# A change to a kernel

A Trainium2 kernel in raw Bass. Each change is traced through the code before it is run; then its result is given, and at the end why.

## The inputs

From the reference program:

~~~python
D_MODEL = 1024
BATCH = 1
SEQ = 256
DEPTH = 1
HEAD_DIM = 64
N_HEADS_TOTAL = D_MODEL // HEAD_DIM
N_HEADS_MOBA = N_HEADS_TOTAL // 2
N_HEADS_SWA = N_HEADS_TOTAL - N_HEADS_MOBA
N_KV_SWA = 2
GQA_GROUP = N_HEADS_SWA // N_KV_SWA
MIX_WIDTH = N_HEADS_TOTAL * HEAD_DIM
MOBA_BLOCK = 256
MOBA_TOPK = 3
MOBA_QCHUNK = 16
SWA_WINDOW = 128
N_BUCKETS = 32
MAX_DISTANCE = 128
D_FF = 4 * D_MODEL
EPS = 1e-6
W_A = N_HEADS_MOBA * HEAD_DIM
W_QB = N_HEADS_SWA * HEAD_DIM
W_KVB = N_KV_SWA * HEAD_DIM
D_IN = 3 * W_A + W_QB + 2 * W_KVB
MLSTM_HEADS = 4
MLSTM_DH = 128
MLSTM_W = MLSTM_HEADS * MLSTM_DH
MLSTM_CHUNK = 128
CONV_W = 5
N_MGATES = 4 * MLSTM_HEADS
DIFF_HEADS = 4
DIFF_DH = 64
DIFF_DV = 2 * DIFF_DH
DIFF_QK_W = DIFF_HEADS * 2 * DIFF_DH
DIFF_W = DIFF_HEADS * DIFF_DV
Q_BLOCK = 128
OFF_MQ = 0
OFF_MK = OFF_MQ + MLSTM_W
OFF_MV = OFF_MK + MLSTM_W
OFF_MO = OFF_MV + MLSTM_W
OFF_MG = OFF_MO + MLSTM_W
OFF_DQ = OFF_MG + N_MGATES
OFF_DK = OFF_DQ + DIFF_QK_W
N_BRANCH = 2
def setup_inputs(seed=0):
    out = dict(first_inputs(seed))
    for name, value in second_inputs(seed + 1).items():
        if name != "x":
            out[name + "_2"] = value
    return out
def setup_inputs(seed=0):
    import zlib
    import numpy as np
    out = dict(_drawn_inputs(seed))
    spreads = {}
    factors = {'sinks': 6.57,
     'b1': 4.704,
     'b2': 8.0,
     'norm_mix_g_2': 6.773,
     'conv_b_2': 8.0,
     'mlstm_norm_g_2': 8.0,
     'diff_lam_2': 5.033,
     'diff_norm_g_2': 8.0,
     'norm_ffn_g_2': 8.0,
     'norm_f_g_2': 5.704}
    for name, (base, spread) in spreads.items():
        noise = np.random.default_rng([zlib.crc32(name.encode()), seed]).standard_normal(out[name].shape)
        drawn = base * np.exp(spread * noise) if base else spread * noise
        out[name] = __import__('jax').numpy.asarray(drawn.astype(out[name].dtype))
    for name, factor in factors.items():
        out[name] = (out[name] * factor).astype(out[name].dtype)
    return out
~~~

## The kernel

This version passes the check below. Parts that the changes do not touch are left out, as marked.

~~~python
from contextlib import ExitStack
import math
import numpy as np
import concourse.bass as bass
from concourse import mybir
ALU = mybir.AluOpType
ACT = mybir.ActivationFunctionType
AX_X = mybir.AxisListType.X
F32 = mybir.dt.float32
BF16 = mybir.dt.bfloat16
F32R = mybir.dt.float32r
P = 128
S = 256
D = 1024
# ... lines 15 to 32 left out
SLOT = 2048
# ... lines 34 to 36 left out
UNIT = 4 * SLOT
BUFFERS = 5
FILL = (3, 4, 0, 1, 2)
UNITS_EACH = 6
# ... lines 41 to 49 left out
G_GATES2 = G_MIX2 + N_MIX2
G_UP = G_GATES2 + N_GATES2
# ... lines 52 to 62 left out
C_IDENT = 0
C_SLOTROW = C_IDENT + P
C_KEEPF = C_SLOTROW + CAP
C_KEEPB = C_KEEPF + S
C_DIST = C_KEEPB + S
C_ONEHOT = C_DIST + NT * S
C_MASK = C_ONEHOT + 384
C_END = C_MASK + 384
A_GAIN, A_BADA, A_B1, A_ROWS = 0, 32, 80, 112
B_CONVW, B_CONVB, B_NMIX, B_NFFN, B_MLN, B_DNG, B_ROWS = 0, 40, 48, 56, 64, 68, 69
def shape_constants():
    c = np.zeros((P, C_END), np.float32)
    p = np.arange(P)
    c[:, C_IDENT:C_IDENT + P] = np.eye(P)
    c[:, C_SLOTROW:C_SLOTROW + CAP] = 1 + np.arange(CAP)
    lower = np.where(p[None, :] <= p[:, None], BIG, -BIG)
    c[:, C_KEEPF:C_KEEPF + P] = BIG
    c[:, C_KEEPF + P:C_KEEPF + S] = lower
    c[:, C_KEEPB:C_KEEPB + P] = lower.T
    c[:, C_KEEPB + P:C_KEEPB + S] = BIG
    for t in range(NT):
        c[:, C_DIST + t * S:C_DIST + (t + 1) * S] = np.abs(t * P + p[:, None] - np.arange(S)[None, :])
    dist = S - 1 - np.arange(383)
    n = np.maximum(dist, 0)
    half = BUCKETS // 2
    large = half + (np.log(np.maximum(n, 1).astype(np.float32) / half) / math.log(128 / half) * half).astype(np.int32)
    bucket = np.where(n < half, n, np.minimum(large, BUCKETS - 1))
    c[bucket, C_ONEHOT + np.arange(383)] = 1.0
    c[:8, C_MASK:C_MASK + 383] = np.where(dist < 0, MASKED, 0.0)
    c[8:16, C_MASK:C_MASK + 383] = np.where((dist < 0) | (dist >= 128), MASKED, 0.0)
    return c
def build_program(nc, A, out, bias_scratch):
    with ExitStack() as ctx:
        def sb(name, shape, dt=F32):
            return ctx.enter_context(nc.sbuf_tensor(name, shape, dt))
        def sems(text):
            return [ctx.enter_context(nc.semaphore(n)) for n in text.split()]
# ... lines 100 to 105 stand in the diff
        hR = nc.alloc_sbuf_tensor_at("hR", [P, 2, KD, S], F32R, offset=ring_at + 4 * (RING_P + 4) * SLOT)
        fR = nc.alloc_sbuf_tensor_at("fR", [P, 2, 2 * MLP_HALF, S], F32R, offset=arena_at)
        expert_ring = nc.alloc_sbuf_tensor_at("expert_ring", [P, BUFFERS, UNIT], F32, offset=ring_at)
        const = sb("const", [P, C_END])
        const_at = nc.sbuf_base - 4 * C_END
        ident = const[:, C_IDENT:C_IDENT + P]
        slotrow = const[:, C_SLOTROW:C_SLOTROW + CAP]
        keepf = const[:, C_KEEPF:C_KEEPF + S]
        keepb = const[:, C_KEEPB:C_KEEPB + S]
        dist = const[:, C_DIST:C_DIST + NT * S]
        onehot = const[0:BUCKETS, C_ONEHOT:C_ONEHOT + 384]
        maskrow = const[0:HEADS, C_MASK:C_MASK + 384]
        xres = sb("xres", [P, NT, D])
        xres_at = nc.sbuf_base - 4 * NT * D
        hT = sb("hT", [P, KD, S])
        hT_at = nc.sbuf_base - 4 * KD * S
        ybuf = sb("ybuf", [P, NT, D])
        work = sb("work", [P, NT, D])
        cols = sb("cols", [P, A_ROWS + B_ROWS])
        colA = cols[:, 0:A_ROWS]
        colB = cols[:, A_ROWS:A_ROWS + B_ROWS]
        ones = sb("ones", [P, P])
        stats = sb("stats", [P, 7, 6])
        eps = sb("eps", [P, 1])
        foreseen = sb("foreseen", [P, 1])
        half_sq = sb("half_sq", [P, NT, 4])
# ... lines 132 to 138 stand in the diff
        fold = sb("fold", [P, 2, KD])
        sinkbc = sb("sinkbc", [P, 8])
        relb = sb("relb", [BUCKETS, HEADS])
        router = sb("router", [P, KD, EXPERTS])
        gain_rows = sb("gain_rows", [P, KD])
        lam = sb("lam", [P, 8])
        mgate = sb("mgate", [P, KD, 16])
        bmg = sb("bmg", [100, 1])
        def view(at, *shape):
            n = int(np.prod(shape))
            assert at + n <= ARENA, (at, shape)
            v = arena[:, at:at + n]
            if len(shape) == 2:
                v = v.rearrange("p (a b) -> p a b", a=shape[0])
            if len(shape) == 3:
                v = v.rearrange("p (a b c) -> p a b c", a=shape[0], b=shape[1])
            return v
        rowsA, rowsB = view(0, P)[0:A_ROWS, :], view(P, P)[0:B_ROWS, :]
        qkT = view(0, 14, S)
        v1 = view(3584, NT, 640)
        biasm = view(4864, HEADS, 384)
        square = view(8192, 2, 512)
        logits = view(11008, 2, 384)
        relu = view(11008, 2, 512)
        G1 = view(12032, D)
        G2 = view(13056, D)
        b2bc = view(14080, D)
        att_s = view(15104, HEADS, 8)
        modrow = view(15232, 3, 512)
        probs = work[:, 0, 0:768].rearrange("p (b n) -> p b n", b=2)
        probsT = work[:, 1, 0:768].rearrange("p (b n) -> p b n", b=2)
        zpad = view(0, 8, S + 4)
        expo = view(0, 2, 1024)
        qkc = view(2080, 8, S)
# ... lines 173 to 185 left out
        mixin = ybuf
        xeT = nc.alloc_sbuf_tensor_at("xeT", [P, 2, KD, GROUP * CAP], F32, offset=hT_at)
        sel = [nc.alloc_sbuf_tensor_at("sel0", [P, EXPERTS, CAP], F32, offset=arena_at + 4 * 16384),
               nc.alloc_sbuf_tensor_at("sel1", [P, EXPERTS, CAP], F32, offset=crep_at)]
        weighted = nc.alloc_sbuf_tensor_at("weighted", [P, 2, NT, 4, CAP], F32, offset=const_at + 4 * C_KEEPF)
        top_rows = nc.alloc_sbuf_tensor_at("top_rows", [P, 3, S], F32, offset=const_at + 4 * C_ONEHOT)
# ... lines 192 to 198 left out
        gfinal = ybuf[:, 0, :]
        expert_rows = nc.alloc_sbuf_tensor_at("expert_rows", [P, 4, 512], F32, offset=xres_at)
        silu, hid, ye = expert_rows[:, 0, :], expert_rows[:, 1, :], expert_rows[:, 3, :]
        hidT = expert_rows[:, 2, :].rearrange("p (c j t) -> p c j t", c=4, j=4)
        PS = ctx.enter_context(nc.psum_tensor("PS", [P, 8, 512], F32))
        sums = PS[:, 4:8, :].rearrange("p (t b) n -> p t (b n)", t=NT)
        loaded = [ctx.enter_context(nc.semaphore(f"loaded{i}")) for i in range(RING_P)]
        unit_loaded = [ctx.enter_context(nc.semaphore(f"unit_loaded{i}")) for i in range(BUFFERS)]
        second_loaded = [ctx.enter_context(nc.semaphore(f"second_loaded{i}")) for i in range(BUFFERS)]
        slot_rounded, slot_split_dve, slot_split_pool = sems("slot_rounded slot_split_dve slot_split_pool")
        (slots_used, ident_in, consts_in, c_in, x_in, rows_in, rows_in_pool, late_in, mg_in, ones_set, cols_turned, cols_set, bias_rows, bias_row_set,
         bias_stored, bias_in, bias_copied, c_acted, crep_set, bg_in, gfinal_in) = sems(
            "slots_used ident_in consts_in c_in x_in rows_in rows_in_pool late_in mg_in ones_set cols_turned cols_set bias_rows bias_row_set "
            "bias_stored bias_in bias_copied c_acted crep_set bg_in gfinal_in")
        modrow_set, mod_turned, modcol_set, folded, g_spread, g_ready = sems(
            "modrow_set mod_turned modcol_set folded g_spread g_ready")
        dve_chain, act_chain, pool_chain = sems("dve_chain act_chain pool_chain")
        win_out = sems("win_out_dve win_out_act")
        kswap_in, = sems("kswap_in")
        scored, logit_set, negmax_set, exp_set, probs_set, probs_turned, probsT_set, weighed = sems(
            "scored logit_set negmax_set exp_set probs_set probs_turned probsT_set weighed")
        wout_first, y1_gained = sems("wout_first y1_gained")
        w1_relu, w1_out, w2_done, half_squared, half_biased, y2_gained, x1_set, x2_set = sems("w1_relu w1_out w2_done half_squared half_biased y2_gained x1_set x2_set")
        mix_out = sems("mix_out_dve mix_out_act")
        (gate_rows, gate_rows_set, gate_ln, gate_m, gate_em, gate_cols, gate_cols_set, pads_set, wg_set,
         bmg_set, conv_set, qk_set, lam_dots, lam_exps, lam_set) = sems(
            "gate_rows gate_rows_set gate_ln gate_m gate_em gate_cols gate_cols_set pads_set wg_set "
            "bmg_set conv_set qk_set lam_dots lam_exps lam_set")
        (unit_scored, unit_read, unit_arg, unit_exp, unit_comb, unit_turned, unit_T, unit_out, raw_set,
         gates_out) = sems(
            "unit_scored unit_read unit_arg unit_exp unit_comb unit_turned unit_T unit_out raw_set gates_out")
        osig_set, gsig_set, var2_set, root2_set, factors2_set, diff_normed, mixed = sems(
            "osig_set gsig_set var2_set root2_set factors2_set diff_normed mixed")
        (logit16, negmax16, exp16, aff_set, aff_rows, best_set, left_set, taken_set, rank_set, rank_cols, sel_set, sel_rest_set,
         weighted_set, seeded, gathered, xe_out) = sems(
            "logit16 negmax16 exp16 aff_set aff_rows best_set left_set taken_set rank_set rank_cols sel_set sel_rest_set "
# ... lines 235 to 241 stand in the diff
            if n in (POST1, N2, POST2, N3):
                return 2 * (n - (n in (N2, N3))) + 2 * t + (n in (N2, N3)) + 1
            return 2 * n + t + 1
        normed, turned = sems("normed turned")
        placed = sems("placed_dve placed_act")
        act_rounded, act_split = sems("act_rounded act_split")
        att_rounded, att_split, ff_split = sems("att_rounded att_split ff_split")
        T1, T2, T3, TBRANCH, T4 = range(5)
        TMIXED = 4
        def slot(g):
            return ring[:, (g + 3) % RING_P, :]
        def arrived(eng, g):
            eng.wait_ge(loaded[g % RING_P], 16 * (g // RING_P + 1))
        def used(g):
            return g + 1
        def pieces(g):
            at = SLOT // 4 if g in BY_POOL else SLOT // 2
            return slice(0, at), slice(at, SLOT)
        def halves(g, part):
            return wR[:, SPLIT.index(g) % 2, part, :]
        def split_done(eng, g):
            by, sem = (BY_POOL, slot_split_pool) if g in BY_POOL else (BY_DVE, slot_split_dve)
            eng.wait_ge(sem, 2 * (by.index(g) + 1))
        def round_slot(eng, g):
            n = SPLIT.index(g)
            arrived(eng, g)
            if n >= 2:
                eng.wait_ge(slots_used, used(SPLIT[n - 2]))
            for piece in pieces(g):
                nc.scalar.activation(halves(g, 0)[:, piece], slot(g)[:, piece], ACT.Copy).then_inc(slot_rounded, 1)
        def residue_slot(eng, by, g):
            n = SPLIT.index(g)
            sem = slot_split_pool if g in BY_POOL else slot_split_dve
            arrived(eng, g)
            for i, piece in enumerate(pieces(g)):
                eng.wait_ge(slot_rounded, 2 * n + i + 1)
                by.tensor_tensor(halves(g, 1)[:, piece], slot(g)[:, piece], halves(g, 0)[:, piece], ALU.subtract)\
                    .then_inc(sem, 1)
        def after(g, k=2):
            return SPLIT[SPLIT.index(g) + k]
# ... lines 282 to 288 stand in the diff
            def __init__(self, eng, sem):
                self.eng, self.sem, self.n = eng, sem, 0
            def __call__(self, instruction):
                self.n += 1
                instruction.then_inc(self.sem, 1)
                self.eng.wait_ge(self.sem, self.n)
        def qk_chunks(chunk):
            v = qkT[:, chunk:chunk + 2, :].rearrange("p m (t s) -> p (m t) s", t=NT)
            return v if chunk in (4, 6) else v[:, :, ::-1]
        def by_rows(w):
            return w.rearrange("(k p) n -> p k n", p=P)
        w_in, w_out, w_ada = by_rows(A["w_in"][0]), by_rows(A["w_out"][0]), A["w_ada"][0]
        w1, w2 = by_rows(A["w1"][0]), by_rows(A["w2"][0])
        w_in2, w_out2 = by_rows(A["w_in_2"][0]), by_rows(A["w_out_2"][0])
        up_a, up_b = by_rows(A["w_up_a_2"][0]), by_rows(A["w_up_b_2"][0])
        def k8(g):
            return slot(g).rearrange("p (k n) -> p k n", k=KD)
        loads = []
        ada_rows = w_ada.rearrange("(p k) n -> k p n", p=P)
        for k in range(8):
            loads.append((slot, ada_rows[k, :, 0:SLOT]))
        for i in range(N_WIN):
            loads.append((k8, w_in[:, :, 256 * i:256 * (i + 1)]))
        for r in (1, 2):
            for k in range(8):
                loads.append((slot, ada_rows[k, :, r * SLOT:(r + 1) * SLOT]))
        for i in range(N_WOUT):
            loads.append((k8, w_out[:, :, 256 * i:256 * (i + 1)]))
        for half in range(2):
            for i in range(half * MLP_HALF, (half + 1) * MLP_HALF):
                loads.append((k8, w1[:, :, 256 * i:256 * (i + 1)]))
            for i in range(half * MLP_HALF, (half + 1) * MLP_HALF):
                loads.append((lambda g: slot(g).rearrange("p (k n) -> p k n", k=2), w2[:, 2 * i:2 * i + 2, :]))
        mix_cols = [256 * i for i in range(6)] + [DIFF0 + 256 * i for i in range(6)] + [1536, 1792]
        gate_cols0 = DIFF0 + 3 * MW
        for c in mix_cols + [gate_cols0 + 256 * i for i in range(N_GATES2)]:
            loads.append((k8, w_in2[:, :, c:c + 256]))
        for half in range(2):
            for w in (up_a, up_b):
                loads.append((lambda g: slot(g).rearrange("p (k n) -> p k n", k=4), w[:, :, 512 * half:512 * half + 512]))
        for i in range(N_WOUT2):
            loads.append((k8, w_out2[:, :, 256 * i:256 * (i + 1)]))
        assert len(loads) == PRELUDE
        block = ctx.enter_context(nc.Block())
# ... lines 333 to 339 stand in the diff
                    else:
# ... lines 341 to 359 stand in the diff
                for half, sem in enumerate((unit_loaded[b], second_loaded[b])):
                    if half == 1 and u >= BUFFERS:
                        sp.wait_ge(pairs_used, 2 * (u - BUFFERS) + 2)
                    sp.dma_start(expert_ring[:, FILL[b], half * UNIT // 2:(half + 1) * UNIT // 2],
                                 down[e, 2 * (kind - 4) + half]).then_inc(sem, 16)
            for t in range(NT):
                for half in range(2):
                    c = slice(512 * half, 512 * (half + 1))
                    sp.wait_ge(final_set, 2 * t + half + 1)
                    sp.dma_start(out[0, t * P:(t + 1) * P, c], work[:, t, c]).then_inc(out_stored, 16)
            sp.wait_ge(out_stored, 16 * 2 * NT)
        @block.tensor
        def _(pe):
            def turn(out_, in_, n=P):
                return nc.tensor.transpose(out_, in_, ident[0:n, 0:n])
            def product(o, weights, tokens, still, start, stop, onto=False):
                first, second = (weights, tokens) if still == "weights" else (tokens, weights)
                nc.tensor.matmul(o, first[0], second[0], start=start, stop=False, skip_group_check=onto)
                nc.tensor.matmul(o, first[0], second[1], start=False, stop=False, skip_group_check=onto)
                return nc.tensor.matmul(o, first[1], second[0], start=False, stop=stop, skip_group_check=onto)
            def parts(g, k):
                split_done(pe, g)
                return [halves(g, part).rearrange("p (k n) -> p k n", k=k) for part in range(2)]
            def channels_out(o, w, cols, acts, ks):
                for n, (kw, ka) in enumerate(ks):
                    mm = product(o, [x[:, kw, cols] for x in w], [acts[:, part, ka, :] for part in range(2)], "weights",
                                 n == 0, n == len(ks) - 1)
                return mm
            def tokens_out(o, w, cols, t, onto=False):
                for k in range(KD):
                    mm = product(o, [x[:, k, cols] for x in w], [hR[:, part, k, t * P:(t + 1) * P] for part in range(2)],
                                 "tokens", k == 0 and not onto, k == KD - 1, onto)
                return mm
            ALL_K = [(k, k) for k in range(KD)]
# ... lines 394 to 413 left out
            def turn_tile(n, src, base, t):
                pe.wait_ge(normed, 2 * n + t + 1)
                if n == TBRANCH:
# ... lines 417 to 437 left out
            for k in range(8):
                ada(G_ADA0 + k, k, 2)
                if k == 2:
                    pe.wait_ge(ident_in, 16)
                    turn_tiles(T1, work, 4)
# ... lines 443 to 448 left out
            pe.wait_ge(act_split, 2 * T1 + 2)
            for i in range(N_WIN):
# ... lines 451 to 459 left out
                elif i < 8:
# ... lines 461 to 539 left out
            turn_tile(T2, work, 2, 0)
# ... lines 541 to 547 left out
            turn_tile(T2, work, 2, 1)
# ... lines 549 to 552 left out
            pe.wait_ge(act_split, 2 * T2 + 2)
# ... lines 554 to 579 left out
            for t in range(NT):
                turn_tile(T3, work, 0, t)
# ... lines 582 to 594 left out
            pe.wait_ge(act_split, 2 * T3 + 2)
            for i in range(N_MIX2):
                if i >= 4:
                    pe.wait_ge(mix_out[i % 2], (i - 4) // 2 + 1)
                if G_MIX2 + i in RAW:
                    continue
# ... lines 601 to 655 left out
            for u in range(2 * MH + 1):
# ... lines 657 to 660 left out
                if u < 2 * MH:
                    if u >= 2:
                        pe.wait_ge(gates_out, u - 1)
                    weights_still(G_GATES2 + u, 6 + u % 2)
                if u >= 1:
                    unit_values(u - 1)
            turn_tiles(TBRANCH, work, 0)
            pe.wait_ge(act_split, 2 * TBRANCH + 2)
# ... lines 669 to 685 left out
            pe.wait_ge(act_split, 2 * TMIXED + 2)
# ... lines 687 to 690 left out
            wout2(3, 0).then_inc(wout2_first, 1)
            wout2(2, 1).then_inc(slots_used, 1)
            wout2(3, 1).then_inc(slots_used, 1)
            for t in range(NT):
                turn_tile(T4, work, 0, t)
# ... lines 696 to 714 left out
            def gather(group):
# ... lines 716 to 719 left out
                for k in range(KD):
                    o = PS[:, 2 + k // 4, (k % 4) * P:(k % 4 + 1) * P]
                    for t in range(NT):
                        mm = nc.tensor.matmul(o, work[:, t, k::KD], sel[t][:, GROUP * group:GROUP * (group + 1), :]
# ... lines 724 to 726 left out
            def unit_arrived(u, half):
                if half == 0:
                    pe.wait_ge(unit_loaded[u % BUFFERS], first_of(u))
                elif halved(u):
                    pe.wait_ge(second_loaded[u % BUFFERS], second_of(u))
            gather(0)
            for e in range(EXPERTS):
                own = slice(CAP * (e % GROUP), CAP * (e % GROUP + 1))
                for kind in range(4):
                    if e % GROUP == 0 and kind < 2:
                        pe.wait_ge(xe_out, 2 * (e // GROUP) + kind + 1)
                    u = UNITS_EACH * e + kind
                    for r in range(4):
                        if r % 2 == 0:
                            unit_arrived(u, r // 2)
                        k = 4 * (kind % 2) + r
                        w = expert_ring[:, FILL[u % BUFFERS], r * SLOT:(r + 1) * SLOT]
                        for j in range(4):
                            mm = nc.tensor.matmul(PS[32 * j:32 * j + 32, kind // 2, :], xeT[:, e // GROUP % 2, k, own],
                                                  w[:, 512 * j:512 * (j + 1)], start=(k == 0), stop=(k == KD - 1),
                                                  tile_position=(0, 32 * j))
                        if r % 2 == 1:
                            mm.then_inc(pairs_used, 1)
                if e % GROUP == GROUP - 1 and e + 1 < EXPERTS:
                    gather(e // GROUP + 1)
                    pe.wait_ge(xe_out, 2 * (e // GROUP + 2))
                pe.wait_ge(hid_set, e + 1)
                for c in range(4):
                    mm = turn(PS[:, 2, c * P:(c + 1) * P], hid[:, c::4])
                mm.then_inc(hid_turned, 1)
                pe.wait_ge(weighted_set, e + 1)
                for t in range(NT):
                    mm = turn(PS[:, 0, t * P:(t + 1) * P], weighted[:, e % 2, t, :, :].rearrange("p q c -> p (q c)"))
                mm.then_inc(selx_turned, 1)
# ... lines 761 to 774 stand in the diff
                pe.wait_ge(ye_set, e + 1)
                for t in range(NT):
                    for half in range(2):
                        mm = nc.tensor.matmul(PS[:, 4 + 2 * t + half, :], selx[64 * half:64 * half + 64, t * P:(t + 1) * P],
                                              ye[64 * half:64 * half + 64, :], start=False, stop=False,
                                              skip_group_check=True, tile_position=(64 * half, 0))
                    mm.then_inc((scattered_first, scattered)[t], 1)
        @block.vector
        def _(dve):
            V = nc.vector
            then = Chain(dve, dve_chain)
            def factor(n, t):
                dve.wait_ge(root_set, root_of(n, t))
                then(V.reciprocal(stats[:, n, 4 + t:5 + t], stats[:, n, 2 + t:3 + t]))
                return stats[:, n, 4 + t:5 + t]
            def norm_tile(n, t, src=xres):
                V.tensor_scalar(work[:, t, :], src[:, t, :], factor(n, t), None, ALU.mult).then_inc(normed, 1)
            def norm(n, src=xres):
                for t in range(NT):
                    norm_tile(n, t, src)
            def place_tile(n, base, dst, scale, shift, t):
                dve.wait_ge(turned, 4 * n + 2 * t + 1)
                for k in range(4):
                    o, i = dst[:, k, t * P:(t + 1) * P], PS[:, base + 2 * t, k * P:(k + 1) * P]
                    if shift is None:
                        last = V.tensor_scalar(o, i, scale(k), None, ALU.mult)
                    else:
                        last = V.tensor_scalar(o, i, scale(k), shift(k), ALU.mult, ALU.add)
                last.then_inc(placed[0], 1)
            def place(n, base, dst, scale, shift):
                for t in range(NT):
                    place_tile(n, base, dst, scale, shift, t)
            def residue_tile(n, src, t):
                tile = slice(t * P, (t + 1) * P)
                dve.wait_ge(act_rounded, 2 * n + t + 1)
                V.tensor_tensor(hR[:, 1, :, tile], src[:, :, tile], hR[:, 0, :, tile], ALU.subtract).then_inc(act_split, 1)
# ... lines 811 to 843 left out
            for i in range(N_WIN):
# ... lines 845 to 850 left out
                if i % 2:
                    continue
# ... lines 853 to 915 left out
            def spread_gain(n, bank):
                half = slice(512 * (n % 2), 512 * (n % 2) + 512)
                G, bg = (G1, G2)[n // 2], ybuf[:, n // 2, half]
# ... lines 919 to 930 left out
            V.tensor_tensor(ybuf[:, :, first], PS[:, 4:6, :], G1[:, first].unsqueeze(1).to_broadcast([P, NT, 512]), ALU.mult)\
                .then_inc(y1_gained, 1)
            def first_sum(t):
                dve.wait_ge(squared, root_of(POST1, t))
                V.tensor_tensor(ybuf[:, t, 512:D], PS[:, t, :], G1[:, 512:D], ALU.mult).then_inc(y1_gained, 1)
                r = factor(POST1, t)
                dve.wait_ge(y1_gained, t + 2)
                V.scalar_tensor_tensor(xres[:, t, :], ybuf[:, t, :], r, xres[:, t, :], ALU.mult, ALU.add).then_inc(x1_set, 1)
# ... lines 939 to 969 left out
            def second_sum(t):
                for c in range(2):
# ... lines 972 to 976 left out
                    V.tensor_tensor(work[:, t, half], PS[:, 4 + 2 * t + c, :], G2[:, half], ALU.mult).then_inc(y2_gained, 1)
                r = factor(POST2, t)
                dve.wait_ge(y2_gained, 2 * t + 2)
                V.scalar_tensor_tensor(xres[:, t, :], work[:, t, :], r, xres[:, t, :], ALU.mult, ALU.add).then_inc(x2_set, 1)
# ... lines 981 to 1018 left out
            for i in range(N_MIX2):
# ... lines 1020 to 1024 left out
                if i % 2:
                    continue
# ... lines 1027 to 1033 left out
                elif i == 4:
                    last = V.tensor_copy(vo[:, :, 0:256], tokens_)
                elif i < 10:
                    last = V.tensor_copy(dqk[:, 2 * (i - 6):2 * (i - 6) + 2, :], turned_)
                elif i == 10:
# ... lines 1039 to 1110 left out
            def unit_stats(u):
                dve.wait_ge(raw_set, u + 1)
                for t in range(NT):
                    last = V.bn_stats(bn6[:, 8 * t + u, :], work[:, t, u * P:(u + 1) * P])
# ... lines 1115 to 1118 left out
            for u in range(2 * MH + 1):
# ... lines 1120 to 1123 left out
                elif u < 2 * MH:
# ... lines 1125 to 1127 left out
                if u >= 1:
                    dve.wait_ge(unit_out, u)
                    V.tensor_copy(work[:, :, (u - 1) * P:u * P], PS[:, 5, 0:S].rearrange("p (t n) -> p t n", t=NT))\
# ... lines 1131 to 1143 left out
            for t in range(NT):
                for u in range(MH):
                    n = 8 * t + u
                    w = work[:, t, u * P:(u + 1) * P]
                    last = V.tensor_scalar(w, w, mv[:, n, 0:1], bn6[:, n, 3:4], ALU.subtract, ALU.mult)
                then(last)
                V.tensor_tensor(work[:, t, 0:MW], work[:, t, 0:MW], vo[:, t, MW:2 * MW], ALU.mult).then_inc(normed, 1)
            mixT = mixin[:, :, :].rearrange("p t d -> p (t d)").rearrange("p (k s) -> p k s", k=KD)
            place(TBRANCH, 0, mixT,
                  lambda k: colB[:, B_MLN + k:B_MLN + k + 1] if k < MH else colB[:, B_DNG:B_DNG + 1], None)
            residue_act(TBRANCH, mixT)
# ... lines 1155 to 1157 left out
            for half in range(2):
                for br in range(2):
                    if half == 0:
                        residue_slot(dve, V, G_UP + 2 + br)
                    elif br == 0:
# ... lines 1163 to 1167 left out
                    dst = (hflat[:, 1024 * half:1024 * (half + 1)], work[:, half, :])[br]
                    last = V.tensor_tensor(dst, ps, gate, ALU.mult)
                then(last)
                V.tensor_tensor(hflat[:, 1024 * half:1024 * (half + 1)], hflat[:, 1024 * half:1024 * (half + 1)],
                                work[:, half, :], ALU.add).then_inc(mixed, 1)
            for half in range(2):
                ks = slice(4 * half, 4 * half + 4)
                dve.wait_ge(act_rounded, 2 * TMIXED + half + 1)
                V.tensor_tensor(hR[:, 1, ks, :], hT[:, ks, :], hR[:, 0, ks, :], ALU.subtract).then_inc(act_split, 1)
            for i in range(1, N_WOUT2):
                residue_slot(dve, V, G_WOUT2 + i)
            for t in range(NT):
                norm_tile(N4, t, sums)
# ... lines 1181 to 1223 left out
            for e in range(EXPERTS):
# ... lines 1225 to 1229 left out
                dve.wait_ge(pairs_used, 2 * (UNITS_EACH * e + 4))
# ... lines 1231 to 1237 left out
            for t in range(NT):
                last_x = PS[:, 4 + 2 * t:6 + 2 * t, :].rearrange("p b n -> p (b n)")
                r = factor(NLAST, t)
                for c in (slice(0, 512), slice(512, D)):
                    V.scalar_tensor_tensor(work[:, t, c], last_x[:, c], r, gfinal[:, c], ALU.mult, ALU.mult)\
                        .then_inc(final_set, 1)
        @block.scalar
        def _(act):
# ... lines 1246 to 1248 left out
            act.dma_start(ccol[:, :], A["c"][0].rearrange("(p k) -> p k", p=P)).then_inc(c_in, 16)
            act.dma_start(const[:, 0:P], A["shape_constants"][:, 0:P]).then_inc(ident_in, 16)
            for at, n, name in ((B_CONVB, 8, "conv_b_2"), (B_NMIX, 8, "norm_mix_g_2"),
                                (B_NFFN, 8, "norm_ffn_g_2"), (B_MLN, 4, "mlstm_norm_g_2"), (B_DNG, 1, "diff_norm_g_2")):
                act.dma_start(rowsB[at:at + n, :], A[name][0].rearrange("(c p) -> c p", p=P)).then_inc(rows_in, 16)
            def everywhere(row, n):
                return bass.AP(row.tensor, row.offset, [[0, P], [1, n]])
            def late_loads():
                act.dma_start(relb[:, :], A["rel_bias"]).then_inc(consts_in, 16)
                act.dma_start(const[:, P:C_END], A["shape_constants"][:, P:C_END]).then_inc(consts_in, 16)
                act.dma_start(sinkbc[:, :], everywhere(A["sinks"], 8)).then_inc(late_in, 16)
                act.dma_start(lambc[:, :, :].rearrange("p a d -> p (a d)"), everywhere(A["diff_lam_2"], 256))\
                    .then_inc(late_in, 16)
                act.dma_start(router[:, :, :], A["w_router_2"][0].rearrange("(k p) e -> p k e", p=P)).then_inc(late_in, 16)
                act.dma_start(gain_rows[:, :], A["norm_ffn_g_2"][0].rearrange("(p k) -> p k", p=P)).then_inc(late_in, 16)
                act.dma_start(mgate[:, :, :], w_in2[:, :, GATE0:GATE0 + 16]).then_inc(mg_in, 16)
                act.wait_ge(bmg_set, 1)
                for part, at in ((0, 0), (64, 4), (32, 8), (96, 12)):
                    act.dma_start(bmg[part:part + 4, :], A["b_mgate_2"][0, at:at + 4]
                                  .rearrange("(a b) -> a b", b=1)).then_inc(mg_in, 16)
                act.dma_start(b2bc, everywhere(A["b2"], D)).then_inc(late_in, 16)
                act.dma_start(G1, everywhere(A["norm_gains"][0, 1], D)).then_inc(late_in, 16)
                act.dma_start(G2, everywhere(A["norm_gains"][0, 3], D)).then_inc(late_in, 16)
            def root(n, t, src, junk):
                N.activation(junk[:, t, :], src[:, t, :], ACT.Square, accum_out=stats[:, n, t:t + 1]).then_inc(squared, 1)
                act.wait_ge(squared, root_of(n, t))
                N.activation(stats[:, n, 2 + t:3 + t], stats[:, n, t:t + 1], ACT.Sqrt, scale=1.0 / D, bias=eps[:, :])\
                    .then_inc(root_set, 1)
            def half_square(n, t, src):
                at = 2 * (n == POST2)
                N.activation((work if n == POST1 else ybuf)[:, t, 0:512], src, ACT.Square, accum_out=half_sq[:, t, at:at + 1]).then_inc(half_squared, 1)
# ... lines 1280 to 1282 left out
            def root_rest(n, t, src):
                at = 2 * (n == POST2)
                N.activation((work if n == POST1 else ybuf)[:, t, 512:D], src, ACT.Square, accum_out=stats[:, n, t:t + 1]).then_inc(squared, 1)
# ... lines 1286 to 1291 left out
            def roots(n, src, junk, ready=None):
                for t in range(NT):
                    if ready:
                        act.wait_ge(ready, t + 1)
                    root(n, t, src, junk)
# ... lines 1297 to 1317 left out
            roots(N1, xres, work)
# ... lines 1319 to 1325 left out
            for i in range(N_WIN):
                if i + 2 < N_WIN:
                    round_slot(act, G_WIN + i + 2)
                if i % 2 == 0:
                    continue
# ... lines 1331 to 1341 left out
            bg = A["b_ada"][0]
            act.dma_start(ybuf[:, 0, :], everywhere(bg[2 * D:3 * D], D)).then_inc(bg_in, 16)
            act.dma_start(ybuf[:, 1, :], everywhere(bg[5 * D:6 * D], D)).then_inc(bg_in, 16)
# ... lines 1345 to 1380 left out
            root(N2, 0, xres, ybuf)
# ... lines 1382 to 1387 left out
            root(N2, 1, xres, ybuf)
# ... lines 1389 to 1413 left out
            root(N3, 0, xres, ybuf)
# ... lines 1415 to 1420 left out
            root(N3, 1, xres, ybuf)
# ... lines 1422 to 1425 left out
            for i in range(N_MIX2):
# ... lines 1427 to 1431 left out
                if i % 2 == 0:
                    continue
# ... lines 1434 to 1440 left out
                elif i == 5:
                    dst, src = vo[:, :, 256:512], tokens_
                elif i < 10:
                    dst, src = dqk[:, 2 * (i - 6):2 * (i - 6) + 2, :], turned_
                elif i == 11:
# ... lines 1446 to 1471 left out
            for u in range(2 * MH + 1):
# ... lines 1473 to 1477 left out
                if u + 1 < 2 * MH:
                    unit_exps(u + 1)
                if u < 2 * MH:
                    round_slot(act, G_GATES2 + u + 2)
                    act.wait_ge(slots_used, used(G_GATES2 + u))
                    N.activation(gT[:, 2 * u:2 * u + 2, :].rearrange("p m s -> p (m s)"), PS[:, 6 + u % 2, :], ACT.Copy)\
                        .then_inc(gates_out, 1)
            expect(ACT.Sqrt)
            act.wait_ge(var2_set, 1)
            N.activation(bn6[:, :, 2], bn6[:, :, 0], ACT.Sqrt).then_inc(root2_set, 1)
            act.wait_ge(factors2_set, 1)
            for t in range(NT):
                for u in range(MH, 2 * MH):
                    n, w = 8 * t + u, work[:, t, u * P:(u + 1) * P]
                    last = N.activation(w, w, ACT.Copy, scale=bn6[:, n, 4:5])
                last.then_inc(diff_normed, 1)
            mixT = mixin[:, :, :].rearrange("p t d -> p (t d)").rearrange("p (k s) -> p k s", k=KD)
            place(TBRANCH, 0, mixT,
                  lambda k: colB[:, B_MLN + k:B_MLN + k + 1] if k < MH else colB[:, B_DNG:B_DNG + 1], None)
            act.wait_ge(gates_out, 8)
            for half in range(2):
                for br in range(2):
                    if half == 0:
                        round_slot(act, G_UP + 2 + br)
                    elif br == 0:
                        round_slot(act, G_WOUT2)
                    g = gT[:, 8 * br + 4 * half:8 * br + 4 * half + 4, :].rearrange("p k s -> p (k s)")
                    N.activation(g, g, ACT.Sigmoid).then_inc(gsig_set, 1)
            act.wait_ge(slots_used, used(G_UP + N_UP - 1))
            for half in range(2):
                ks = slice(4 * half, 4 * half + 4)
                act.wait_ge(mixed, half + 1)
                N.activation(hR[:, 0, ks, :], hT[:, ks, :], ACT.Copy).then_inc(act_rounded, 1)
            for g in range(G_WOUT2 + 1, G_WOUT2 + N_WOUT2):
# ... lines 1512 to 1520 stand in the diff
            for t in range(NT):
                last = N.activation(aff[:, t, :], PS[:, 0, t * EXPERTS:(t + 1) * EXPERTS], ACT.Exp,
                                    bias=aff_s[:, t:t + 1], accum_out=aff_s[:, 2 + t:3 + t])
            last.then_inc(exp16, 1)
            act.wait_ge(exp16, 1)
            expect(ACT.Silu)
            for e in range(EXPERTS):
                act.wait_ge(pairs_used, 2 * (UNITS_EACH * e + 2))
                if e == 0:
                    act.wait_ge(seeded, 1)
                N.activation(silu[:, :], PS[:, 0, :], ACT.Silu).then_inc(silu_set, 1)
                if e == EXPERTS - GROUP:
                    act.wait_ge(gathered, 2 * EXPERTS // GROUP)
                    act.dma_start(gfinal, everywhere(A["norm_f_g_2"], D)).then_inc(gfinal_in, 16)
                act.wait_ge(selx_turned, e + 1)
                N.activation(selx[:, :], PS[:, 0, 0:S], ACT.Copy).then_inc(selx_ready, 1)
                act.wait_ge(pairs_used, 2 * (UNITS_EACH * e + 6))
                N.activation(ye[:, :], PS[:, 3, :], ACT.Copy).then_inc(ye_set, 1)
            expect(ACT.Sqrt)
            for t in range(NT):
                act.wait_ge((scattered_first, scattered)[t], EXPERTS)
                N.activation(ybuf[:, 1, :], PS[:, 4 + 2 * t:6 + 2 * t, :].rearrange("p b n -> p (b n)"), ACT.Square,
                             accum_out=stats[:, NLAST, t:t + 1]).then_inc(squared, 1)
                act.wait_ge(squared, 2 * NLAST + t + 1)
                N.activation(stats[:, NLAST, 2 + t:3 + t], stats[:, NLAST, t:t + 1], ACT.Sqrt, scale=1.0 / D,
                             bias=eps[:, :]).then_inc(root_set, 1)
        @block.gpsimd
        def _(pool):
            G = nc.gpsimd
            then = Chain(pool, pool_chain)
            pool.dma_start(rowsA[A_GAIN:A_GAIN + 32, :], A["norm_gains"][0].rearrange("g (c p) -> (g c) p", p=P))\
                .then_inc(rows_in_pool, 16)
            for at, n, name in ((A_BADA, 48, "b_ada"), (A_B1, 32, "b1")):
                pool.dma_start(rowsA[at:at + n, :], A[name][0].rearrange("(c p) -> c p", p=P)).then_inc(rows_in_pool, 16)
            pool.dma_start(rowsB[B_CONVW:B_CONVW + 40, :], A["conv_w_2"][0].rearrange("j (c p) -> (j c) p", p=P))\
                .then_inc(rows_in_pool, 16)
            pool.wait_ge(bias_row_set, 1)
            pool.dma_start(bias_scratch, logits[0:HEADS, 0, :]).then_inc(bias_stored, 16)
            pool.wait_ge(bias_stored, 16)
            for h in range(HEADS):
                src = bass.AP(bias_scratch.tensor, bias_scratch.offset + h * 384, [[1, P], [1, S]])
                pool.dma_start(biasm[:, h, 0:S], src).then_inc(bias_in, 16)
            pool.wait_ge(bias_in, 16 * HEADS)
            G.tensor_copy(biasm[:, :, S:384], biasm[:, :, P:S]).then_inc(bias_copied, 1)
            pool.wait_ge(x1_set, 1)
            pool.wait_ge(mg_in, 16 * 5)
            then(G.memset(wg, 0.0))
            for at, row in ((0, 0), (4, 64), (8, 32), (12, 96)):
                G.tensor_copy(wg[:, :, row:row + 4], mgate[:, :, at:at + 4]).then_inc(wg_set, 1)
            pool.wait_ge(x2_set, 2)
            G.memset(zpad[:, :, 0:2], 0.0)
            G.memset(zpad[:, :, S + 2:S + 4], 0.0).then_inc(pads_set, 1)
            G.memset(rows2[0:36, :, :], 0.0).then_inc(pads_set, 1)
            pool.wait_ge(normed, 2 * T3 + 2)
            for g in BY_POOL:
                residue_slot(pool, G, g)
_INS = ["x", "c", "w_in", "w_out", "sinks", "rel_bias", "w_ada", "b_ada", "norm_gains", "w1", "b1", "w2", "b2",
        "norm_mix_g_2", "w_in_2", "b_mgate_2", "conv_w_2", "conv_b_2", "mlstm_norm_g_2", "diff_lam_2", "diff_norm_g_2",
        "w_up_a_2", "w_up_b_2", "w_out_2", "norm_ffn_g_2", "w_router_2", "w_gate_e_2", "w_up_e_2", "w_down_e_2",
        "norm_f_g_2"]
# ... lines 1581 to 1587 stand in the diff
        if name == "norm_f_g_2":
            a = a.reshape(1, D)
        arrays[f"in_{name}"] = a
        aps[name] = nc.dram_tensor(f"in_{name}", a.shape, mybir.dt.from_np(a.dtype), kind="ExternalInput").ap()
    out = nc.dram_tensor("out", (1, S, D), F32, kind="ExternalOutput").ap()
    bias_scratch = nc.dram_tensor("bias_scratch", [HEADS, 384], F32, kind="Internal").ap()
    build_program(nc, aps, out, bias_scratch)
    r = _run(nc, [arrays], core_ids=[0])
    return r.results[0]["out"]
~~~

## The check

Each version is built for the chip and then run in the instruction-level simulator with its race detector on. The run must end, and the outputs must be finite and agree with the reference within bounds. A version can fail by a data race, a semaphore race, a deadlock, NaN or inf, wrong values, a read of memory that it has not written, or a refusal by the build. The simulator fills memory that was never written with NaN and refuses most reads of bytes that still belong to an earlier tile.

## Change 1, to the kernel above

~~~diff
--- before.py
+++ after.py
@@ -100,6 +100,7 @@
         ring = sb("ring", [P, RING, SLOT])
         ring_at = nc.sbuf_base - 4 * RING * SLOT
         ARENA = 16896
+        ahead = sb("ahead", [P, 2 * SLOT])
         arena = sb("arena", [P, ARENA])
         arena_at = nc.sbuf_base - 4 * ARENA
         wR = nc.alloc_sbuf_tensor_at("wR", [P, 2, 2, SLOT], F32R, offset=ring_at + 4 * RING_P * SLOT)
@@ -132,7 +133,8 @@
         crep = sb("crep", [P, KD, 32])
         lambc = sb("lambc", [P, 4, HD])
         crep_at = nc.sbuf_base - 4 * 2 * 256
-        selx = sb("selx", [P, S])
+        ahead_last = ybuf[:, :, :].rearrange("p t d -> p (t d)")
+        selx = nc.alloc_sbuf_tensor_at("selx", [P, S], F32, offset=const_at + 4 * C_DIST)
         ccol = sb("ccol", [P, KD])
         cact = sb("cact", [P, KD])
         modcol = sb("modcol", [P, 3, 4, 4])
@@ -235,7 +237,7 @@
             "weighted_set seeded gathered xe_out")
         pairs_used, selx_turned, selx_ready, silu_set, hid_set, hid_turned, hidT_set, ye_set, scattered_first, scattered = sems(
             "pairs_used selx_turned selx_ready silu_set hid_set hid_turned hidT_set ye_set scattered_first scattered")
-        wout2_first, final_set, out_stored = sems("wout2_first final_set out_stored")
+        ahead_loaded, wout2_first, final_set, out_stored = sems("ahead_loaded wout2_first final_set out_stored")
         squared, root_set = sems("squared root_set")
         N1, POST1, N2, POST2, N3, N4, NLAST = range(7)
         def root_of(n, t):
@@ -282,7 +284,7 @@
         def first_of(u):
             return 16 * (u // BUFFERS + 1)
         def halved(u):
-            return u % UNITS_EACH >= 4 or u == BUFFERS
+            return u % UNITS_EACH >= 4 and u != BUFFERS
         def second_of(u):
             return 16 * sum(halved(v) for v in range(u % BUFFERS, u + 1, BUFFERS))
         class Chain:
@@ -333,7 +335,10 @@
         @block.sync
         def _(sp):
             sp.dma_start(xres[:, :, :], A["x"][0].rearrange("(t p) d -> p t d", p=P)).then_inc(x_in, 16)
+            down = A["w_down_e_2"][0].rearrange("e (q p c) n -> e q p (c n)", q=4, p=P)
             for g, (dst, src) in enumerate(loads):
+                if g == G_GATES2 + 4:
+                    sp.dma_start(ahead[:, :], down[0, 2]).then_inc(ahead_loaded, 16)
                 if g >= RING_P:
                     if g - RING_P in SPLIT:
                         split_done(sp, g - RING_P)
@@ -341,19 +346,23 @@
                         sp.wait_ge(slots_used, used(g - RING_P))
                 sp.dma_start(dst(g), src).then_inc(loaded[g % RING_P], 16)
             gate_up = [A[n][0].rearrange("e (p h k) n -> e h p (k n)", p=P, h=2) for n in ("w_gate_e_2", "w_up_e_2")]
-            down = A["w_down_e_2"][0].rearrange("e (q p c) n -> e q p (c n)", q=4, p=P)
             for u in range(EXPERTS * UNITS_EACH):
                 e, kind, b = u // UNITS_EACH, u % UNITS_EACH, u % BUFFERS
                 if u == 0:
                     sp.wait_ge(normed, 2 * TBRANCH + 2)
                 if u == 1:
+                    sp.wait_ge(act_split, 2 * TBRANCH + 2)
+                    sp.dma_start(ahead_last, down[0, 3][:, 0:SLOT]).then_inc(ahead_loaded, 16)
                     sp.wait_ge(mixed, 2)
                 if u == 2:
                     split_done(sp, PRELUDE - 3)
                 if u == 3:
                     sp.wait_ge(slots_used, PRELUDE)
                 if u >= BUFFERS:
-                    sp.wait_ge(pairs_used, 2 * (u - BUFFERS) + (1 if halved(u) else 2))
+                    sp.wait_ge(pairs_used, 2 * (u - BUFFERS) + (1 if halved(u) or u == BUFFERS else 2))
+                if u == BUFFERS:
+                    sp.dma_start(expert_ring[:, FILL[b], 0:SLOT], down[0, 3][:, SLOT:2 * SLOT]).then_inc(unit_loaded[b], 16)
+                    continue
                 if kind < 4 and not halved(u):
                     sp.dma_start(expert_ring[:, FILL[b], :], gate_up[kind // 2][e, kind % 2]).then_inc(unit_loaded[b], 16)
                     continue
@@ -761,14 +770,23 @@
                 pe.wait_ge(hidT_set, e + 1)
                 for q in range(4):
                     u = UNITS_EACH * e + 4 + q // 2
-                    unit_arrived(u, q % 2)
-                    w = expert_ring[:, FILL[u % BUFFERS], (q % 2) * UNIT // 2:(q % 2 + 1) * UNIT // 2]\
-                        .rearrange("p (c n) -> p c n", c=4)
+                    if u != BUFFERS:
+                        unit_arrived(u, q % 2)
+                        w = expert_ring[:, FILL[u % BUFFERS], (q % 2) * UNIT // 2:(q % 2 + 1) * UNIT // 2]\
+                            .rearrange("p (c n) -> p c n", c=4)
+                    elif q == 2:
+                        pe.wait_ge(ahead_loaded, 32)
+                        w = ahead[:, :].rearrange("p (c n) -> p c n", c=4)
+                    else:
+                        pe.wait_ge(unit_loaded[0], first_of(u))
                     for c in range(4):
+                        if u == BUFFERS and q == 3:
+                            w = (ahead_last if c < 2 else expert_ring[:, FILL[0], 0:SLOT]).rearrange("p (c n) -> p c n", c=2)
                         for half in range(2):
                             at = 2 * half + c % 2
                             mm = nc.tensor.matmul(PS[32 * at:32 * at + 32, 3, :], hidT[:, c, q, :],
-                                                  w[:, c, 512 * half:512 * (half + 1)], start=(q == 0 and c < 2),
+                                                  w[:, c % 2 if u == BUFFERS and q == 3 else c, 512 * half:512 * (half + 1)],
+                                                  start=(q == 0 and c < 2),
                                                   stop=(q == 3 and c >= 2), tile_position=(0, 32 * at))
                     mm.then_inc(pairs_used, 1)
                 pe.wait_ge(selx_ready, e + 1)
@@ -1512,9 +1530,9 @@
                 round_slot(act, g)
             expect(ACT.Sqrt)
             act.wait_ge(wout2_first, 1)
-            root(N4, 0, sums, ybuf)
+            root(N4, 0, sums, work)
             act.wait_ge(slots_used, PRELUDE)
-            root(N4, 1, sums, ybuf)
+            root(N4, 1, sums, work)
             place(T4, 0, hT, lambda k: colB[:, B_NFFN + k:B_NFFN + k + 1], None, split=False)
             expect(ACT.Exp)
             act.wait_ge(negmax16, 1)
@@ -1581,7 +1599,7 @@
 def kernel(**inputs):
     import concourse.bacc as _bacc
     from concourse.bass_utils import run_bass_kernel_spmd as _run
-    nc = _bacc.Bacc("TRN2", target_bir_lowering=False, num_devices=1)
+    nc = _bacc.Bacc("TRN2", target_bir_lowering=False, num_devices=1, dynamic_dma_scratch_size=1024)
     arrays, aps = {}, {}
     for name in _INS + ["shape_constants"]:
         a = shape_constants() if name == "shape_constants" else np.ascontiguousarray(inputs[name])
~~~

### Trace

1. The hunks in order:
   - `ahead = sb("ahead", [P, 2 * SLOT])`, 16384 bytes per partition, allocated between `ring` and `arena`.
   - `selx` moves to `const_at + 4 * C_DIST`. `ahead_last` is a flat view of `ybuf`.
   - New semaphore `ahead_loaded`.
   - `halved(5)` turns from true to false.
   - SP loads `ahead` before load g == G_GATES2+4, loads `ahead_last` at u == 1, and for u == 5 loads only a quarter unit into `expert_ring[:, 3, 0:SLOT]`.
   - PE takes q = 2 and q = 3 of expert 0 from `ahead`, `ahead_last` and that quarter.
   - The N4 roots use `work` as junk output instead of `ybuf`.
   - `dynamic_dma_scratch_size=1024`.

2. Space. `ahead` adds 16384 bytes and `selx` gives back 1024. If the scratch was the 16 KiB that the Trainium skill's SBUF page gives, it gives back 15360, so growth is zero.
   The printed tensors before the change come to:
   - `arena` 67584, `const` 1952*4 = 7808, and `xres`, `hT`, `ybuf`, `work` 32768, together 108160.
   - `cols` 724, `ones` 512, `stats` 168, `eps` and `foreseen` 8, `half_sq` 32, together 1444.
   - `crep`, `lambc` and `selx` 3072.
   - The remaining small ones (`ccol`, `cact`, `modcol`, `fold`, `sinkbc`, `relb`, `router`, `gain_rows`, `lam`, `mgate`, `bmg`) about 1.5 KB, with EXPERTS 16.
   
   That is about 114150 without `ring`. Against about 212800 usable, about 98700 remains, so `ring` is at most 12 slots of 8192 bytes (98304).

3. How large is `ring`? `wR` sits at slot RING_P and takes 4 slots. `hR` sits at RING_P+4 and takes 2*8*256 = 4096 floats, 2 slots. If both lie inside `ring`, RING is RING_P+6.
   PRELUDE counts 8 + 9 + 16 + 4 + 32 + 14 + 8 + 4 + 4 = 99 loads. At u == 2, unit position FILL[2] = 0 (slots 0 to 3) is refilled after `split_done(sp, PRELUDE - 3)`, that is g = 96. With RING_P = 6, `slot(g)` is (g+3)%6: g = 93, 94, 95, 96 lie in slots 0, 1, 2, 3. That fits exactly, so RING_P = 6 and RING = 12, the maximum of step 2. The constants themselves are in left-out lines, but three printed facts agree on them.

4. What does `expert_ring` cover? It is `[P, BUFFERS, UNIT]` at `ring_at`: 5 * 8192 floats, 20 slots, 163840 bytes. This exceeds `ring`, and 20 slots plus `arena` exceed SBUF, so the tail lay in `arena` by intent: 20 - 12 = 8 slots, `arena[0:16384]`. `sel0` begins at `arena_at + 4 * 16384`, right behind that tail, and its 512 floats end at ARENA = 16896. This confirms the layout of the old version.

5. What does inserting `ahead` do? `ring_at` is taken as `nc.sbuf_base - 4 * RING * SLOT` straight after `ring`, so the base grows upward and `ahead` follows `ring` directly, where slots 12 and 13 of `expert_ring` are. Position 3 (slots 12 to 15) is now `ahead` plus `arena[0:4096]`. Position 4 is `arena[4096:12288]`. `arena_at` is computed after its own allocation and stays right for `fR` and `sel0`.

6. Does any code write position 3 while `ahead` is live? FILL[0] = 3, so u = 0 uses it:
   `sp.dma_start(expert_ring[:, FILL[b], :], gate_up[kind // 2][e, kind % 2])`.
   This fills all 32768 bytes, the first 16384 of which are `ahead`. Earlier SP issued `sp.dma_start(ahead[:, :], down[0, 2]).then_inc(ahead_loaded, 16)`. Between them SP waits for split or used slots and `normed` 2*3+2 = 8. No printed SP line waits on `ahead_loaded`; the only printed wait is PE's `pe.wait_ge(ahead_loaded, 32)`, which comes after expert 0's gate and up matmuls. The Trainium skill's DMA page states that two DMAs on one queue are not ordered in their writes, and that only the full completion semaphore orders them. So two DMA writes to the same bytes stand unordered.

7. Can the PE wait order them indirectly? It needs 32, and the second increment comes from the `ahead_last` load at u == 1, after u = 0 was issued. `normed` and `slots_used` come from DVE and PE work on other loads, so none carries the completion of the `ahead` load. The overlap stays open.

8. Even with lucky timing the contents are wrong. PE at e = 0 reads u = 0 as gate weights from position 3, and then `ahead` as down block 2. The later u = 0 load has replaced it. Then u = 5 writes `expert_ring[:, 3, 0:SLOT]`, which is `ahead[:, 0:SLOT]`, after `pairs_used` 1, while q == 2 reads `ahead` with no wait on `unit_loaded[0]` for u = 5. That is a second unordered pair, DMA write against PE read, and q == 2 would multiply other weights.

9. Remaining places, briefly. `halved(5)` false makes `second_of` skip u = 5, matching the single `unit_loaded[0]` increment: `first_of(5)` = 32, met by u = 0 and u = 5. `ahead_loaded` is waited on at its full total of 32, so sharing it by two DMAs is harmless.

10. `ahead_last` in `ybuf`: SP waits `act_split` 8, which follows the residue reads of `mixT` in `ybuf`. The N4 junk now goes to `work`, where root t follows `mixed` (waited by ACT) and `norm_tile` follows `root_set`. `gfinal` overwrites `ybuf[:, 0]` only after the last `gathered`. These close on the printed lines.

11. `selx` at C_DIST takes 256 of the 512 floats. `weighted` is 512 floats over KEEPF and KEEPB and ends at C_DIST; `top_rows` starts at C_ONEHOT. No visible neighbour overlaps it. The last reads of `dist` are in left-out lines. Whether 1024 bytes of scratch suffice for the GpSimd DMAs, the Trainium skill does not say.

12. Ranking. The first conflict is between the `ahead` load and the u = 0 expert load, whose writes share 16384 bytes per partition with no wait between. It exists on every schedule and is met before the wrong down weights can reach the output. The forecast is a data race.

Verdict before the run: it fails with a data race (chance of passing: 5 in 100).

### Result

The version failed with a data race.

~~~text
RaceCondition: Single-core race (core 0)
READ(ahead) without proper synchronization with prior op WRITE(expert_ring_52) that updates unit_loaded0 to 32, but this READ only waited on unit_loaded0 >= 16. The prior op is SDMA packets on HWDGE queue of SP (qSPDynamicHW) engines 0,1,2,3,4,5,6,7,8,9,10,11,12,13,14,15 (#108 on engine 0).
Prior Instruction I-270 :  SP DMACopy wait:S[pairs_used]>=1 out=[dt.float32@expert_ring_52_set+24576:[[40960, 128], [1, 2048]]] in=[dt.float32@in_w_down_e_2_set+1574912:[[4096, 128], [1, 2048]]] queue=qSPDynamicHW mode=Copy oob_is_err=True cce_op=AluOpType.bypass single_packet=False ant_dge_precooked=True  update:S[unit_loaded0]+=16
Current Instruction I-4742 :  PE Matmult wait:S[ahead_loaded]>=32 out=[dt.float32@PS_set+1536:[[4096, 32], [1, 512]]] in=[dt.float32@ahead_set:[[4096, 128], [1, 512]], dt.float32@expert_rows_59_set+1088:[[2048, 128], [1, 32]]] start_tensor_calc=False stop_tensor_calc=False tile_size=(128, 32) tile_position=(0, 0) 
~~~

## Trying a fix

Steps 5 and 8 found this: `expert_ring_52_set+24576` is FILL[0] * UNIT, whose bytes `ahead` shares; I-270 writes u = 5 there while I-4742 reads q = 2. Adjacent `ring` and `arena` cure it. Also, u = 10 waits for 11, but q = 3 signals slot 0's last read at 12.

~~~diff
--- before.py
+++ after.py
@@ -101,7 +101,7 @@
         ring_at = nc.sbuf_base - 4 * RING * SLOT
         ARENA = 16896
-        ahead = sb("ahead", [P, 2 * SLOT])
         arena = sb("arena", [P, ARENA])
         arena_at = nc.sbuf_base - 4 * ARENA
+        ahead = sb("ahead", [P, 2 * SLOT])
         wR = nc.alloc_sbuf_tensor_at("wR", [P, 2, 2, SLOT], F32R, offset=ring_at + 4 * RING_P * SLOT)
         hR = nc.alloc_sbuf_tensor_at("hR", [P, 2, KD, S], F32R, offset=ring_at + 4 * (RING_P + 4) * SLOT)
@@ -360,5 +360,5 @@
                     sp.wait_ge(slots_used, PRELUDE)
                 if u >= BUFFERS:
-                    sp.wait_ge(pairs_used, 2 * (u - BUFFERS) + (1 if halved(u) or u == BUFFERS else 2))
+                    sp.wait_ge(pairs_used, 2 * (u - BUFFERS) + (1 if u == BUFFERS or halved(u) and u != 2 * BUFFERS else 2))
                 if u == BUFFERS:
                     sp.dma_start(expert_ring[:, FILL[b], 0:SLOT], down[0, 3][:, SLOT:2 * SLOT]).then_inc(unit_loaded[b], 16)
~~~

With `ahead` behind `arena`, the five units again cover `ring` and `arena[0:16384]`, and neither u = 0 nor u = 5 touches `ahead`. The space total is unchanged. For u = 10 the wait becomes 12, which PE reaches using units up to 5 and the two early loads, so no cycle arises. The remaining risk is a left-out user of `ybuf` or of the `dist` columns. Chance of passing: 86 in 100.

The patched version passed the check.

The run confirms that the build accepts the new order of allocations and that no race is reported with both hunks in; it was not run on a chip. The patch cures the fault and keeps the whole change. It gives up one overlap: the first half of u = 10 now waits for q == 3 of expert 0. No run tested either hunk alone, so the need for the second rests on the code.

## Why change 1 failed

`expert_ring` runs 40960 floats from `ring_at`, past the end of `ring`; before the change `arena` came next and took the tail. A DMA write and a compute read of the same bytes need an order between them whatever the names, and here the u = 5 write and the q == 2 read had none. By the Trainium skill's DMA page, data has landed only once the full completion count is waited for, and PE's earlier wait on `unit_loaded[0]` counted u = 0 alone.

A second rule covers u = 10: a refill must be ordered after the last compute read of the bytes that it replaces. Before the change q == 2 alone read the first half of that position, so 11 was enough; with the quarter of q == 3 there, it is not.

A chip would be harmed by the overlap (not run): u = 0 also puts gate weights over all of `ahead`, so the down product would use wrong weights.

The trace in hindsight. The forecast of a data race was right. Step 5 decided it, and step 8 named the reported pair. As a forecast of the report, step 12 is wrong in "The first conflict is between the `ahead` load and the u = 0 expert load": the message names the u = 5 write and the q == 2 read. The u = 0 write is ordered after the `ahead` load. By the DMA page, each engine's completion increment lands only after every earlier write from that engine. Both the `ahead` load and the ring loads after it have 128 partitions and use all 16 engines. Before SP issues load 98, it waits until load 92, issued after `ahead`, has been split or used, so `ahead` has landed by then. Step 6 is therefore wrong in "So two DMA writes to the same bytes stand unordered", step 7 in "so none carries the completion of the `ahead` load. The overlap stays open", and step 12 in "with no wait between" and "It exists on every schedule". The harm of u = 0 is that it replaces `ahead` before q == 2 reads it, as step 8 says. The load numbers rest on the count of PRELUDE and on the inferred RING_P = 6.

Steps 3 to 5 inferred `ring`'s size, because its constants are left out. The offset 24576 is 3 * UNIT whatever that size is; that the write there meets a read at the start of `ahead` agrees with 12 slots of 2048 floats.

Step 9 missed u = 10, whose first half waits for 2 * 5 + 1 = 11, reached after q == 2, while q == 3 still reads the quarter at the same position. The second hunk raises this to 12. The one reported race did not show this pair; it follows from the printed waits.

To carry over. When a buffer is inserted between two allocations, check for views placed by offset that run past the first into the second. When a unit's contents are rearranged, recount the wait of the next load into the same position.
